# A change to a kernel

A Trainium2 kernel in Tile. Each change is traced through the code before it is run; then its result is given, and at the end why.

## The inputs

From the reference program:

~~~python
D_MODEL = 1024
BATCH = 1
SEQ = 1024
DEPTH = 1
DEC_BATCH = 1
DEC_SEQ = 32
PAST_LEN = 2048
CHUNK = 64
A_HEADS = 16
A_KV_HEADS = 2
A_HEAD_DIM = 64
A_GROUP = A_HEADS // A_KV_HEADS
WINDOW = 128
WIN_CHUNKS = WINDOW // CHUNK
A_Q_W = A_HEADS * A_HEAD_DIM
A_KV_W = A_KV_HEADS * A_HEAD_DIM
NUM_BUCKETS = 32
MAX_DISTANCE = 128
B_HEADS = 8
B_KEY_DIM = 128
B_VAL_DIM = D_MODEL // B_HEADS
B_KEY_W = B_HEADS * B_KEY_DIM
B_VAL_W = B_HEADS * B_VAL_DIM
D_FF = 2816
CONV_W = 3
PLE_DIM = 256
EPS = 1e-6
NEG_INF = -1e30
_SPLIT_SIZES = (A_Q_W, A_KV_W, A_KV_W, B_KEY_W, B_KEY_W, B_VAL_W, B_VAL_W, D_MODEL, D_MODEL)
IN_COLS = sum(_SPLIT_SIZES)
SPLIT_POINTS = tuple(int(s) for s in np.cumsum(_SPLIT_SIZES)[:-1])
kernel_name = "hybrid_swa_hgrn2_convffn_stream_step"
_drawn_inputs = setup_inputs
def setup_inputs(seed: int = 0) -> dict:
    key = jax.random.key(seed)
    ks = jax.random.split(key, 32)
    f32 = jnp.float32
    def nrm(k, shape, scale):
        return jax.random.normal(k, shape, f32) * scale
    def gain(k, shape):
        return 1.0 + 0.05 * jax.random.normal(k, shape, f32)
    w_cache = min(WINDOW, PAST_LEN)
    return {
        "x_prompt": nrm(ks[0], (BATCH, SEQ, D_MODEL), 1.0),
        "x_sample": nrm(ks[1], (DEC_BATCH, DEC_SEQ, D_MODEL), 1.0),
        "cache_win_k": nrm(ks[2], (DEPTH, DEC_BATCH, w_cache, A_KV_HEADS, A_HEAD_DIM), 1.0),
        "cache_win_v": nrm(ks[3], (DEPTH, DEC_BATCH, w_cache, A_KV_HEADS, A_HEAD_DIM), 1.0),
        "state_hgrn": nrm(ks[4], (DEPTH, DEC_BATCH, B_HEADS, B_KEY_DIM, B_VAL_DIM), 0.5),
        "cache_ffn_conv": nrm(ks[5], (DEPTH, DEC_BATCH, CONV_W - 1, D_FF), 1.0),
        "p_prompt": nrm(ks[6], (DEPTH, BATCH, SEQ, PLE_DIM), 1.0),
        "p_sample": nrm(ks[7], (DEPTH, DEC_BATCH, DEC_SEQ, PLE_DIM), 1.0),
        "rel_bias_table": nrm(ks[8], (NUM_BUCKETS, A_HEADS), 0.5),
        "lb_logits": nrm(ks[9], (DEPTH + 1, B_KEY_W), 0.5),
        "g_pre_mix": gain(ks[10], (DEPTH, D_MODEL)),
        "w_in": nrm(ks[11], (DEPTH, D_MODEL, IN_COLS), D_MODEL ** -0.5),
        "attn_sinks": nrm(ks[12], (DEPTH, A_HEADS), 0.5),
        "g_hgrn_out": gain(ks[13], (DEPTH, B_VAL_DIM)),
        "w_br_a": nrm(ks[14], (DEPTH, A_Q_W, D_MODEL), A_Q_W ** -0.5),
        "w_br_b": nrm(ks[15], (DEPTH, B_VAL_W, D_MODEL), B_VAL_W ** -0.5),
        "w_out": nrm(ks[16], (DEPTH, D_MODEL, D_MODEL), D_MODEL ** -0.5),
        "g_post_mix": gain(ks[17], (DEPTH, D_MODEL)),
        "g_pre_ffn": gain(ks[18], (DEPTH, D_MODEL)),
        "w_up": nrm(ks[19], (DEPTH, D_MODEL, 2 * D_FF), D_MODEL ** -0.5),
        "w_conv": nrm(ks[20], (DEPTH, CONV_W, D_FF), CONV_W ** -0.5),
        "b_conv": nrm(ks[21], (DEPTH, D_FF), 0.02),
        "w_down": nrm(ks[22], (DEPTH, D_FF, D_MODEL), D_FF ** -0.5),
        "g_post_ffn": gain(ks[23], (DEPTH, D_MODEL)),
        "w_ple": nrm(ks[24], (DEPTH, PLE_DIM, D_MODEL), PLE_DIM ** -0.5),
        "w_ple_gate": nrm(ks[25], (DEPTH, D_MODEL, D_MODEL), D_MODEL ** -0.5),
    }
def setup_inputs(seed=0):
    import zlib
    import numpy as np
    out = dict(_drawn_inputs(seed))
    spreads = {}
    factors = {'attn_sinks': 8.0, 'b_conv': 4.99}
    for name, (base, spread) in spreads.items():
        noise = np.random.default_rng([zlib.crc32(name.encode()), seed]).standard_normal(out[name].shape)
        drawn = base * np.exp(spread * noise) if base else spread * noise
        out[name] = __import__('jax').numpy.asarray(drawn.astype(out[name].dtype))
    for name, factor in factors.items():
        out[name] = (out[name] * factor).astype(out[name].dtype)
    return out
~~~

## The kernel

This version passes the check below. Parts that the changes do not touch are left out, as marked.

~~~python
from contextlib import ExitStack
import numpy as np
import concourse.bass as bass
import concourse.tile as tile
from concourse import mybir
from concourse.masks import make_identity
from concourse._compat import with_exitstack
F32 = mybir.dt.float32
F32R = mybir.dt.float32r
I32 = mybir.dt.int32
AF = mybir.ActivationFunctionType
ALU = mybir.AluOpType
AX = mybir.AxisListType
P = 128
# ... lines 15 to 51 left out
):
# ... lines 53 to 55 left out
    wp = ctx.enter_context(tc.tile_pool(name="wp", bufs=1, side="left"))
    lctx = ExitStack()
    lp = lctx.enter_context(tc.tile_pool(name="lp", bufs=1, side="left"))
    dp = ctx.enter_context(tc.tile_pool(name="dp", bufs=1, space=bass.MemoryType.DRAM))
# ... lines 60 to 63 left out
    def right(name, bufs=1):
        return tc.tile_pool(name=name, bufs=bufs, side="right", reuse_waits="tile")
    dma, gdma = nc.sync.dma_start, nc.gpsimd.dma_start
    V, S, G, E = nc.vector, nc.scalar, nc.gpsimd, nc.tensor
# ... lines 68 to 89 left out
    rb_d = dp.tile([16, 24, 384], F32, name="rb_d")
# ... lines 91 to 139 left out
        raws.append(raw or wp.tile([P, kt, n], F32, tag="wr", name=nm("wr"), bufs=2))
# ... lines 141 to 170 left out
    def rsqrt(pool, out, v, n, bufs=2):
# ... lines 172 to 191 left out
    pp = pctx.enter_context(tc.tile_pool(name="pp", bufs=1, space=PSUM))
# ... lines 193 to 239 left out
    def norm_rows(rs, tiles, out):
        n, r = sum(m_ for _, m_ in tiles), max(m_ for _, m_ in tiles)
        t = tr_bank()
        for i, (c, m_) in enumerate(tiles):
            E.matmul(t[:, c:c + m_], rs[:r, i:i + 1].to_broadcast([r, P]), ident[:r, :m_],
# ... lines 245 to 251 left out
    with right("ap") as ap:
# ... lines 253 to 262 left out
                                op=ALU.subtract)
                V.tensor_copy(K2[i][z, c:c + n], K2[i][a, c:c + n].bitcast(F32))
        def k_spread(src, c, n):
            kh = lp.tile([P, GMAX], F32R, tag="gt", name=nm("kh"), bufs=2)
            kl = lp.tile([P, GMAX], F32R, tag="gt", name=nm("kl"), bufs=2)
            split(kh[:, :n], kl[:, :n], src)
            for i in range(2):
                a = slice(64 * i, 64 * i + 64)
                for z in (slice(0, 64), slice(64, 128)):
                    for K, part in ((K1, kh), (K2, kl)):
                        for q_, c_, o_, n_ in c:
                            q_(K[i][z, c_:c_ + n_].bitcast(F32), part[a, o_:o_ + n_].bitcast(F32))
        def v_parts(src, rows, n):
            s = src.rearrange("p (g d) -> p g d", g=2)
            S.copy(Vs[:rows, n, :, 0, :], s)
            V.tensor_tensor(Vs[:rows, n, :, 1, :], s, Vs[:rows, n, :, 0, :].bitcast(F32),
                            op=ALU.subtract)
        def flat(t):
            return t[0, 0].rearrange("t g d -> t (g d)")
        def k_out(g, b):
            o, n = GR[g]
            kt_ = ap.tile([P, GMAX], F32, tag="kt", name=nm("kt"), bufs=2)
            S.copy(kt_[:, :n], b[:, :n])
            if g < 2:
                k_spread(kt_[:, :n], ((dma, o, 0, n),), n)
                return
            k_spread(kt_[:, :n], ((dma, o, 0, 256), (gdma, 1152, SO, 32)), n)
            def rows(c, m_, dst):
                t = tr_bank()
                E.transpose(t[:m_, 0:P], kt_[:, c:c + m_], ident[:])
                kr = ap.tile([P, P], F32, tag="kr", name=nm("kr"), bufs=2)
                S.copy(kr[:m_], t[:m_, 0:P])
                dma(flat(dst), kr[:m_])
            for a in ((P, P, o_pk), (SO, 32, o_sk)):
                k_rows.append(lambda a=a: rows(*a))
        k_rows, v_rows = [], []
        def v_out(g, b):
            n = GR[g][1]
            tag, bufs = (("kt", 2), ("qa", 4), ("qb", 4))[g]
            vt = ap.tile([P, GMAX], F32, tag=tag, name=nm("vt"), bufs=bufs)
            S.copy(vt[:, :n], b[:, :n])
            def rows(i, c, m_, smp):
                t = tr_bank()
                E.transpose(t[:m_, 0:P], vt[:, c:c + m_], ident[:])
                v_parts(t[:m_, 0:P], m_, 9 if smp else 3 * g + i)
                if g == 2 and i > 0:
                    vr = ap.tile([P, P], F32, tag="kr", name=nm("vr"), bufs=2)
                    S.copy(vr[:m_], t[:m_, 0:P])
                    dma(flat(o_sv if smp else o_pv), vr[:m_])
            for i, tile_ in enumerate(token_tiles(g)):
                v_rows.append(lambda i=i, t=tile_: rows(i, *t))
        def cache_load():
            for src in (cache_win_k, cache_win_v):
                cached.append(ap.tile([P, P], F32, tag="ck", name="ckv", bufs=2))
                dma(cached[-1][:], flat(src))
        cached = []
        def cache_parts():
            ck, cv_ = cached
            t = tr_bank()
            E.transpose(t[:, 0:P], ck[:], ident[:])
            kt_ = ap.tile([P, GMAX], F32, tag="kt", name="ckt", bufs=2)
            S.copy(kt_[:, 0:P], t[:, 0:P])
            k_parts(kt_[:, 0:P], 1024, P)
            v_parts(cv_[:], P, 8)
        actx = ExitStack()
        qs, biases, yas, probs, o8 = {}, {}, {}, {}, {}
        def q_out(i):
            def out(g, b):
                n = GR[g][1]
                qa = ap.tile([P, 384], F32R, tag="qa", name=nm("qa"), bufs=4)
                qb = ap.tile([P, 384], F32R, tag="qb", name=nm("qb"), bufs=4)
                if g == 2:
                    G.memset(qa[:, n + 32:384].bitcast(F32), 0.0)
                S.mul(qa[0:64, :n], b[0:64, :n], -0.125)
                V.scalar_tensor_tensor(qa[64:128, :n], b[0:64, :n], -0.125, qa[0:64, :n].bitcast(F32),
                                       op0=ALU.mult, op1=ALU.subtract)
                S.mul(qb[64:128, :n], b[64:128, :n], -0.125)
                V.scalar_tensor_tensor(qb[0:64, :n], b[64:128, :n], -0.125,
                                       qb[64:128, :n].bitcast(F32), op0=ALU.mult, op1=ALU.subtract)
                if g == 2:
# ... lines 343 to 349 stand in the diff
                row = rb_d[2 * i + h]
                src = bass.AP(tensor=row.tensor, offset=row.offset + 127,
                              ap=[[368, 8], [383, 16], [1, 256]])
                dma(bias[:, h, :], src)
            G.memset(bias[0:64, :, 192:256], BIG)
            G.memset(bias[64:128, :, 0:64], BIG)
            biases[i] = bias
        def bias_load8(i):
            bias8 = aq.tile([64, 160], F32, tag="bias8", name=nm("bias8"), bufs=1)
            for h in range(2):
                row = rb_d[2 * i + h]
                src = bass.AP(tensor=row.tensor, offset=row.offset + 127,
                              ap=[[368, 2], [383, 16], [1, 160]])
                dma(bias8[32 * h:32 * h + 32, :], src)
            biases[i, 8] = bias8
            yas[i] = aq.tile([P, T], F32, tag="ya", name=nm("ya"), bufs=2)
        def span(j):
            if j == 8:
                return 32, 1024, 160, 0, ((8, 0, P), (9, P, 32))
            if j == 0:
                return P, 0, P, P, ((0, P, P),)
            return P, (j - 1) * P, 256, 0, ((j - 1, 0, P), (j, P, P))
        def scores8(i):
            s, q, kv, m_ = s_bank(), qs[i, 2][0], i // 4, 64
            E.matmul(s[:, 0:160], q[:, SO:SO + P], K1[kv][:, 1024:1184], start=True, stop=False)
            E.matmul(s[:, 0:160], q[:, SO:SO + P], K2[kv][:, 1024:1184], start=False, stop=True)
            st = aq.tile([P, 2, 2], F32, tag="st", name=nm("st"), bufs=4)
            mx, tot = st[:m_, 0, 0:1], st[:m_, 1, 0:1]
            G.tensor_copy(sc8[:m_, 160:161], nsink8[:m_, i:i + 1])
            V.tensor_tensor_reduce(out=sc8[:m_, 0:160], in0=s[:m_, 0:160], in1=biases[i, 8][:],
                                   scale=1.0, scalar=nsink8[:m_, i:i + 1], op0=ALU.add,
                                   op1=ALU.min, accum_out=mx)
            S.activation(sc8[:m_, 0:161], sc8[:m_, 0:161], AF.Exp, bias=mx, scale=-1.0,
                         accum_out=tot)
            V.reciprocal(tot, tot)
            V.tensor_scalar(sc8[:m_, 0:160], sc8[:m_, 0:160], tot, None, op0=ALU.mult)
        def scores(i, j):
            if j == 8:
                scores8(i)
                return
            m_, k0, nk, b0, tl = span(j)
            e_ = b0 + nk
            g, c = (2, SO) if j == 8 else (j // 3, (j % 3) * P)
            kv, bias = i // 4, biases[i]
            s = s_bank()
            for h, q in enumerate(qs[i, g]):
                o = s[:, h * 256 + b0:h * 256 + e_]
                E.matmul(o, q[:, c:c + P], K1[kv][:, k0:k0 + nk], start=True, stop=False)
                E.matmul(o, q[:, c:c + P], K2[kv][:, k0:k0 + nk], start=False, stop=True)
            sc = aq.tile([P, 2, 260], F32, tag="sc", name=nm("sc"), bufs=5)
            st = aq.tile([P, 2, 2], F32, tag="st", name=nm("st"), bufs=4)
            G.tensor_copy(sc[:m_, :, e_], nsink[:m_, 2 * i:2 * i + 2])
            for h in range(2):
                V.tensor_tensor_reduce(
                    out=sc[:m_, h, b0:e_], in0=s[:m_, h * 256 + b0:h * 256 + e_],
                    in1=bias[:m_, h, b0:e_], scale=1.0, scalar=nsink[:m_, 2 * i + h:2 * i + h + 1],
                    op0=ALU.add, op1=ALU.min, accum_out=st[:m_, 0, h:h + 1])
            for h in range(2):
                S.activation(sc[:m_, h, b0:e_ + 1], sc[:m_, h, b0:e_ + 1], AF.Exp,
                             bias=st[:m_, 0, h:h + 1], scale=-1.0, accum_out=st[:m_, 1, h:h + 1])
            V.reciprocal(st[:m_, 1, :], st[:m_, 1, :])
            V.tensor_scalar(sc[:m_, 0, b0:e_], sc[:m_, 0, b0:e_], st[:m_, 1, 0:1], None, op0=ALU.mult)
            if i:
                S.mul(sc[:m_, 1, b0:e_], sc[:m_, 1, b0:e_], st[:m_, 1, 1:2])
            else:
                V.tensor_scalar(sc[:m_, 1, b0:e_], sc[:m_, 1, b0:e_], st[:m_, 1, 1:2], None, op0=ALU.mult)
            probs[i, j] = sc
        def turn(i, j):
            m_, k0, nk, b0, tl = span(j)
            sc = probs.get((i, j))
            ph = aq.tile([P, 2, 2 * P], F32R, tag="ph", name=nm("ph"), bufs=4)
            pl = aq.tile([P, 2, 2 * P], F32R, tag="pl", name=nm("pl"), bufs=4)
            t = mm_bank() if j in (2, 6) else tr_bank()
            n = 2 * len(tl) * m_
            ph, pl = (x[:].rearrange("p a b -> p (a b)")[:, :n] for x in (ph, pl))
            if j == 8:
                for a in range(2):
                    E.transpose(t[:, a * P:(a + 1) * P], sc8[:, a * P:(a + 1) * P], ident[:])
                split(*(x.rearrange("p (a b) -> p a b", b=64) for x in (ph, pl)),
                      t[:, 0:2 * P].rearrange("p (a b) -> p a b", b=P)[:, :, :64])
# ... lines 430 to 482 left out
        def step(f, *a):
            with behind(E, V, S):
                f(*a)
        with tc.tile_pool(name="np", bufs=1, side="right", reuse_waits="tile") as np_:
            def load_tile(xt, g, n):
                t = np_.tile([P, D], F32, tag="x", name=nm("x"), bufs=8)
                rows = load_x(t, g, n, x_prompt, x_sample)
                xt.append((t, rows))
                if rows < P:
                    G.memset(t[32:64], 0.0)
                    G.memset(t[64:P], 0.0)
            def sums_tile(g):
                ss = np_.tile([P, 3], F32, tag="ss", name=nm("ss"), bufs=3)
# ... lines 496 to 498 left out
            def square(g, n):
                t, rows = xt[g][n]
                sq = np_.tile([P, D], mybir.dt.bfloat16, tag="sq", name=nm("sq"), bufs=1)
                S.activation(sq[:rows], t[:rows], AF.Square, accum_out=ss[g][:rows, n:n + 1])
            def root(g):
                v, y, t, r, q = (x[:] for x in (ss[g], *(
                    np_.tile([P, 3], F32, tag=f"n{i}", name=nm("n"), bufs=3) for i in range(4))))
                V.tensor_scalar(v, v, 1.0 / D, EPS, op0=ALU.mult, op1=ALU.add)
                S.activation(y, v, AF.Sqrt)
                V.reciprocal(y, y)
                V.scalar_tensor_tensor(t, y, -0.5, y, op0=ALU.mult, op1=ALU.mult)
                V.tensor_tensor(t, t, v, op=ALU.mult)
                V.scalar_tensor_tensor(r, t, 1.5, y, op0=ALU.add, op1=ALU.mult)
                V.tensor_tensor(q, v, r, op=ALU.mult)
                rs.append(r)
                roots.append(q)
            def scale(e, g, n, cols=slice(0, D)):
                t, rows = xt[g][n]
                z = t[:rows, cols]
                if e is S:
                    S.mul(z, z, rs[g][:rows, n:n + 1])
                else:
                    V.tensor_scalar(z, z, rs[g][:rows, n:n + 1], None, op0=ALU.mult)
            def root_rows(g):
                sr.append(np_.tile([P, GMAX], F32, tag="rb", name=nm("rb"), bufs=2))
                norm_rows(roots[g], row_tiles(g), sr[g][:, :GR[g][1]])
            def turn_(g, k, b):
                hb[g, k] = b
                for n, (t, rows) in enumerate(xt[g]):
                    E.transpose(b[:, n * P:(n + 1) * P], t[:, k * P:(k + 1) * P], ident[:])
            def h_part(g, k):
                split(La[g][k], Lb[g][k], hb[g, k][:, :GR[g][1]], g_pre[:, k:k + 1])
            def x_store(g, k):
                o, n_ = GR[g]
                xc = np_.tile([P, GMAX], F32, tag="xc", name=nm("xc"), bufs=4)
                V.tensor_tensor(xc[:, :n_], hb.pop((g, k))[:, :n_], sr[g][:, :n_], op=ALU.mult)
                dma(xt_d[:, k, o:o + n_], xc[:, :n_])
            def vector_rows():
                g0 = np_.tile([8, P], F32, name="g0rows")
                gdma(g0[:], g_pre_mix.rearrange("o (r p) -> (o r) p", p=P))
                gv = np_.tile([85, P], F32, name="gvrows")
                for r, a, n in ((0, g_post_mix, 8), (8, g_pre_ffn, 8), (16, g_post_ffn, 8),
                                (24, lb_logits, 16)):
                    gdma(gv[r:r + n], a.rearrange("o (r p) -> (o r) p", p=P))
                gdma(gv[40:41], g_hgrn_out)
                cv = np_.tile([88, P], F32, name="cvrows")
                gdma(cv[0:66], w_conv[0].rearrange("j (r p) -> (j r) p", p=P))
                gdma(cv[66:88], b_conv.rearrange("o (r p) -> (o r) p", p=P))
                gdma(gv[41:85], cache_ffn_conv[0, 0].rearrange("j (r p) -> (j r) p", p=P))
                gdma(tb[:], rel_bias_table)
                gdma(oh[:], buckets)
                return ((g0, 8, ((gvec[:, 0:8], 0, 8),)),
                        (gv, 85, ((gvec[:, 8:49], 0, 41), (cach[:], 41, 85))),
                        (cv, 88, ((cvec[:], 0, 88),)))
            def vectors(rows):
                for src, n, parts in rows:
                    b = tr_bank()
                    E.transpose(b[:, :n], src[:], ident[:n, :n])
                    for dst, lo, hi in parts:
                        V.tensor_copy(dst, b[:, lo:hi])
            def derived():
                l0, l1 = gvec[:, 32:40], gvec[:, 40:48]
                e = np_.tile([P, 2, 8], F32, name="lbe")
                m = np_.tile([P, 8], F32, name="lbm")
                V.tensor_tensor(m[:], l0, l1, op=ALU.max)
                V.tensor_tensor(e[:, 0, :], l0, m[:], op=ALU.subtract)
                V.tensor_tensor(e[:, 1, :], l1, m[:], op=ALU.subtract)
                S.activation(e[:], e[:], AF.Exp)
                V.tensor_tensor(m[:], e[:, 0, :], e[:, 1, :], op=ALU.add)
                V.reciprocal(m[:], m[:])
                V.tensor_tensor(m[:], e[:, 0, :], m[:], op=ALU.mult)
                V.tensor_scalar(c0[:], m[:], 0.5, 0.5, op0=ALU.mult, op1=ALU.add)
                V.tensor_scalar(c1[:], m[:], -0.5, 0.5, op0=ALU.mult, op1=ALU.add)
                V.tensor_scalar(mc1[:], m[:], 0.5, -0.5, op0=ALU.mult, op1=ALU.add)
                V.tensor_scalar(gph[:], g_post, 0.5, None, op0=ALU.mult)
                V.tensor_scalar(ghh[:], gvec[:, 48:49], 0.5, None, op0=ALU.mult)
                cm = np_.tile([P, P], F32, name="cm")
                G.memset(cm[:], -1.0)
                G.affine_select(out=cm[:], in_=cm[:], pattern=[[1, P]], compare_op=ALU.is_ge,
                                fill=0.0, base=0, channel_multiplier=-1)
                V.tensor_copy(cmask[:], cm[:])
                G.memset(Vs[:, 9].bitcast(F32), 0.0)
                gdma(nsink[:], attn_sinks.to_broadcast([P, 16]))
# ... lines 582 to 595 stand in the diff
                load_raw()
            for n in range(3):
                load_tile(xt[1], 1, n)
            load_raw(raw2)
            for n in range(2):
                load_tile(xt[2], 2, n)
            ss = [sums_tile(g) for g in range(3)]
            def warm(n, x=None):
                b = tr_bank()
                for i in range(n):
                    E.transpose(b[:, 0:P], (ident if x is None else x)[:, 0:P], ident[:])
            def weight():
                t = [wp.tile([P, KT, P], F32R, tag="wb", name=nm(s), bufs=8) for s in ("wh", "wl")]
                ready.append(tuple(t))
                ws.append(ready[-1])
                used[0] += 1
            def w_hi(i, z=slice(0, KT)):
                S.copy(ws[i][0][:, z], raws[i][:, z])
            def w_lo(i, z=slice(0, KT)):
                V.tensor_tensor(ws[i][1][:, z], raws[i][:, z], ws[i][0][:, z].bitcast(F32),
                                op=ALU.subtract)
            acc = {}
            def part(g, *ik):
                for i, k in ik:
                    if (g, i) not in acc:
                        acc[g, i] = mm_bank()
                    product(acc[g, i][:, :GR[g][1]], ws[i], ALL, La[g], Lb[g], KS[k:k + 1],
                            k == 0, k == KT - 1)
            def column(g, k, b):
                step(turn_, g, k, b)
                step(h_part, g, k)
            hs = {}
            def first_h(k):
                h = hs[k] = ap.tile([P, GMAX], F32, tag="qb", name=nm("h"), bufs=4)
                V.scalar_tensor_tensor(h[:], hb[0, k][:, :GMAX], g_pre[:, k:k + 1], sr[0][:],
                                       op0=ALU.mult, op1=ALU.mult)
                S.copy(La[0][k], h[:])
            def first_l(k):
                V.tensor_tensor(Lb[0][k], hs[k][:], La[0][k].bitcast(F32), op=ALU.subtract)
            def first_x(k):
                xc = np_.tile([P, GMAX], F32, tag="xc", name=nm("xc"), bufs=4)
                S.copy(xc[:], hb.pop((0, k))[:, :GMAX])
                dma(xt_d[:, k, 0:GMAX], xc[:])
            first = np_.tile([P, 1], F32, name="first")
            S.activation(first[:], ones[:], AF.Sqrt)
            with behind(V):
                warm(12)
            square(0, 0)
            step(square, 0, 1)
            step(vectors, rows[:1])
            step(square, 0, 2)
            xb = [mm_bank(), mm_bank(), s_bank(), s_bank(), o_bank()]
            for k in range(5):
                step(turn_, 0, k, xb[k])
            step(root, 0)
            for _ in range(3):
                weight()
            step(w_hi, 0)
            sr.append(np_.tile([P, GMAX], F32, tag="rb", name=nm("rb"), bufs=2))
            step(norm_rows, rs[0], row_tiles(0), sr[0][:])
            step(turn_, 0, 5, tr_bank())
            step(warm, 10)
            step(w_lo, 0)
            step(first_h, 0)
            step(first_h, 1)
            step(first_l, 0)
            step(part, 0, (0, 0))
            step(first_x, 0)
            step(first_h, 2)
            step(first_l, 1)
            step(part, 0, (0, 1))
            step(w_hi, 1)
            step(first_h, 3)
            step(first_l, 2)
            step(part, 0, (0, 2))
            step(w_lo, 1)
            step(first_x, 1)
            step(square, 1, 0)
            step(first_h, 4)
            step(first_l, 3)
            step(part, 0, (0, 3), (1, 0))
            step(turn_, 0, 6, tr_bank())
            step(first_x, 2)
            step(first_h, 5)
            step(first_l, 4)
            step(part, 0, (1, 1), (0, 4), (1, 2))
            step(turn_, 0, 7, s_bank())
            step(first_h, 6)
            step(first_l, 5)
            step(square, 1, 1)
            step(part, 0, (1, 3), (0, 5), (1, 4))
            step(first_h, 7)
            step(first_l, 6)
            step(w_hi, 2)
            step(part, 0, (0, 6), (1, 5))
            step(first_l, 7)
            step(first_x, 3)
            step(w_lo, 2)
            step(part, 0, (1, 6), (0, 7), (1, 7))
            step(square, 1, 2)
            step(first_x, 4)
            step(part, 0, *((2, k) for k in range(2)))
            load_tile(xt[2], 2, 2)
            step(root, 1)
            for e, n in ((S, 0), (V, 1), (V, 2)):
                step(scale, e, 1, n)
            step(part, 0, *((2, k) for k in range(2, 4)))
            step(first_x, 5)
            step(k_out, 0, acc[0, 0])
            step(turn_, 1, 0, s_bank())
            step(turn_, 1, 1, o_bank())
            step(part, 0, *((2, k) for k in range(4, 6)))
            step(h_part, 1, 0)
            step(h_part, 1, 1)
            step(first_x, 6)
            step(v_out, 0, acc[0, 1])
            step(root_rows, 1)
            step(part, 0, *((2, k) for k in range(6, 8)))
            step(first_x, 7)
            step(turn_, 1, 2, tr_bank())
            step(part, 1, (0, 0), (0, 1))
            step(q_out(0), 0, acc[0, 2])
            step(h_part, 1, 2)
            step(x_store, 1, 0)
            step(turn_, 1, 3, s_bank())
            load_raw()
            La.append(ltile("La", 2))
            Lb.append(ltile("Lb", 2))
            step(part, 1, (1, 0), (1, 1))
            step(h_part, 1, 3)
            step(x_store, 1, 1)
            step(turn_, 1, 4, s_bank())
            step(part, 1, (2, 0), (2, 1))
            for k in range(2, 8):
                if k < 6:
                    step(h_part, 1, k + 2)
                    step(x_store, 1, k)
                if k < 5:
                    step(turn_, 1, k + 3, (o_bank, tr_bank, tr_bank)[k - 2]())
                step(part, 1, *((i, k) for i in range(3)))
                if k < 5:
# ... lines 737 to 742 stand in the diff
                    step(root, 2)
                    for e, n in ((S, 0), (V, 1), (S, 2)):
                        step(scale, e, 2, n)
                if k == 6:
                    step(turn_, 2, 0, s_bank())
                    step(turn_, 2, 1, s_bank())
                    step(h_part, 2, 0)
                    step(h_part, 2, 1)
            step(root_rows, 2)
            for k in range(6, 8):
                step(x_store, 1, k)
            bk = (o_bank, tr_bank, tr_bank, s_bank, s_bank, o_bank)
            for k in range(8):
                if k < 6:
                    step(turn_, 2, k + 2, bk[k]())
# ... lines 758 to 764 stand in the diff
        bias_load(0)
        sc8 = aq.tile([P, 2 * P], F32, name="sc8")
        G.memset(sc8[:], 0.0)
        nsink8 = aq.tile([64, 8], F32, name="nsink8")
        for h in range(2):
            z = slice(32 * h, 32 * h + 32)
            G.tensor_copy(nsink8[z], nsink[z].rearrange("p (i h) -> p i h", h=2)[:, :, h])
        for b, out in zip(banks[1], outs):
            out(1, b)
        blocks, small = [(lambda w=w: w, 2, out) for w, out in zip(ws, outs)], {}
        H_AT = (1, 2, 4, 5)
        of_gates = [b for n in range(N_A) for b in unit(gate_out(GATES[n][0]))]
        for i in range(8):
            lo_ = 2 * len(blocks) if i else 0
            q = unit(q_out(i + 1)) if i < 7 else []
            g = [of_gates.pop(0) for _ in range(G_AT[i])]
            blocks += g + q if i == 0 else q + g
            hi_ = 2 * len(blocks) - (4 if i == 7 else 0)
            if i == 0:
                rows_at = [lambda n=n: v_rows[n]() for n in range(9)] + [cache_parts]
                rows_at += [lambda n=n: k_rows[n]() for n in range(2)]
                for m, f in zip((0, 0, 1, *range(2, 20)), rows_at):
                    on = (E, S, V) if f is cache_parts else (E,)
                    small.setdefault(m, []).append(lambda f=f, on=on: pinned(f, *on))
                for m in (1, 3):
                    small.setdefault(m, []).append(lambda: pinned(load_next, S, V))
                small.setdefault(28, []).append(lambda: lo_by.__setitem__(0, "dma"))
            small.setdefault(lo_ + (4 if i < 7 else 0), []).insert(0, lambda i=i: bias_load8(i))
            if i < 7:
                small.setdefault(lo_ + 2, []).insert(0, lambda i=i: bias_load(i + 1))
            if i in H_AT:
                sums = h_sums(H_AT.index(i))
                next(sums)
                for m in range(4):
                    small.setdefault(lo_ + 2 * m + 1, []).append(
                        lambda sums=sums: pinned(lambda: next(sums), V))
            for j in range(9):
                at = lo_ + (hi_ - lo_) * j // 9
                small.setdefault(at, []).append(lambda i=i, j=j: scores(i, j))
                small.setdefault(at + 3, []).append(lambda i=i, j=j: turn(i, j))
                if j % 2 or j == 8:
                    js = (8,) if j == 8 else (j - 1, j)
                    small.setdefault(at + (5 if j == 8 else 5), []).append(lambda i=i, js=js: values(i, js))
        stream(blocks, small)
        actx.close()
        lo_by[0] = "vector"
    bctx = ExitStack()
    tp = bctx.enter_context(right("tp"))
    TH, TL = [], []
    for j in range(4):
        TH.append(tp.tile([P, 4, 384], F32R, name=f"TH{j}"))
        TL.append(tp.tile([P, 4, 384], F32R, name=f"TL{j}"))
        dma(TL[j][:].bitcast(F32), t_d[j][:])
    def t_split(j):
        for k in (0, 2):
            src = TL[j][:, k:k + 2, :].bitcast(F32)
            S.copy(TH[j][:, k:k + 2, :], src)
            V.tensor_tensor(TL[j][:, k:k + 2, :], src, TH[j][:, k:k + 2, :].bitcast(F32),
                            op=ALU.subtract)
    def rows4(t):
        return [t[:, k, :] for k in range(4)]
    SX = {0: (La[0][0:4], Lb[0][0:4]), 1: (rows4(TH[0]), rows4(TL[0])),
          2: (La[0][4:8], Lb[0][4:8]), 3: (rows4(TH[1]), rows4(TL[1])),
          4: (rows4(TH[2]), rows4(TL[2])), 6: (rows4(TH[3]), rows4(TL[3])),
          7: (La[1][4:8], Lb[1][4:8])}
    GX = {0: (La[2][0:4], Lb[2][0:4]), 2: (La[2][4:8], Lb[2][4:8]),
          5: (La[2][0:4], Lb[2][0:4]), 6: (La[2][4:8], Lb[2][4:8])}
    G_AFTER = {3: N_A + 1, 7: N_A + 3}
    assert N_A + 5 == 14
    BU, unit_at = [], {}
    for h in range(8):
        unit_at[h] = len(BU)
        BU += [(1280 + h * P, 2304 + h * P), (3328 + h * P, 4352 + h * P)]
        if h in G_AFTER:
            BU.append(tuple(GATES[G_AFTER[h] + a][1] for a in range(2)))
    NB = len(BU)
    raw_b, ready_b, gens_b, n_b = {}, [], {}, [0]
    def b_raw(u):
        raw_b[u] = []
        for c in BU[u]:
# ... lines 845 to 860 left out
        V.tensor_tensor(s1, a21, a22, op=ALU.add)
        V.tensor_tensor(s3, a11, a21, op=ALU.add)
        V.tensor_tensor(a11, a11, s1, op=ALU.add)
# ... lines 864 to 867 left out
        V.tensor_tensor(a12, a12, a11, op=ALU.add)
# ... lines 869 to 895 left out
    with right("bp") as bp:
        def bt(tag, cols, bufs, dt=F32):
# ... lines 898 to 902 left out
        G.memset(resets[:], 1.0)
        G.memset(resets[:].rearrange("p (b c) -> p b c", c=64)[:, :, 0:1], 0.0)
        vk_s, am_s = (bp.tile([P, P], F32, name=nm("z")) for _ in range(2))
        for t in (vk_s, am_s):
            G.memset(t[:], 0.0)
        HD = [{} for _ in range(8)]
        ahead_b = 3
        def unit_pieces(u, f1_dest, f1, f2_dest, f2):
# ... lines 911 to 950 left out
            def g1a():
                c["G"] = bank(pb, "G", 1)
                cl("G", 0, True)()
            def g2a():
                c["G"] = bank(pb, "G", 1)
                cl("G", 5, True)()
            return [(st("X", 0, True), e0), (g1a, None), (st("Y", 1, True), e2),
                    (st("X", 2), lambda: f1(0, b("X"))), (cl("G", 2), lambda: f1(2, b("G", 288))),
                    (st("Y", 3), e5), (st("Z", 4, True), e6), (g2a, None), (st("Y", 6), e8),
                    (cl("G", 6), lambda: f2(2, b("G", 288))), (st("Z", 7), e10)]
# ... lines 961 to 1017 left out
        def factors(h, g):
# ... lines 1019 to 1026 left out
            if g == 2:
                for t in (d1, d["tq", g]):
                    G.memset(t[:, n:GMAX], 0.0)
            c3 = cb_[:, :e_].rearrange("p (a b) -> p a b", b=64)
            V.tensor_tensor(d1[:, :e_].rearrange("p (a b) -> p a b", b=64), c3,
                            c3[:, :, 32:33].to_broadcast([P, 2 * nt, 64]), op=ALU.subtract)
# ... lines 1033 to 1036 left out
            V.tensor_tensor(c4[:, :, 1, :], c4[:, :, 1, :],
                            c4[:, :, 0, 63:64].to_broadcast([P, nt, 64]), op=ALU.add)
            q3 = qx[:, :nt * 192].rearrange("p (t c) -> p t c", c=192)
            t3 = tq[:, :e_].rearrange("p (t c) -> p t c", c=P)
            V.tensor_tensor(q3[:, :, P:192], c4[:, :, 1, :],
                            c4[:, :, 0, 32:33].to_broadcast([P, nt, 64]), op=ALU.subtract)
            c2 = cb_[:, :e_].rearrange("p (t c) -> p t c", c=P)
            V.tensor_tensor(ke[:, :e_].rearrange("p (t c) -> p t c", c=P),
                            c2[:, :, P - 1:P].to_broadcast([P, nt, P]), c2, op=ALU.subtract)
# ... lines 1046 to 1067 left out
        def k_turn(h, g):
# ... lines 1069 to 1072 left out
            for i, (c, m_, smp) in enumerate(token_tiles(g)):
                if smp:
                    G.tensor_copy(ke[:, c + m_:c + 2 * m_], d.pop("vt_s"))
# ... lines 1076 to 1079 left out
            if g == 2:
                S.copy(kk[:32, 2, :], t[:32, 2 * P:3 * P])
                S.copy(vk_s[:32], t[32:64, 2 * P:3 * P])
                G.memset(kk[32:64, 2, :], 0.0)
                G.memset(kk[64:P, 2, :], 0.0)
# ... lines 1085 to 1226 left out
    with right("mp") as mp:
# ... lines 1228 to 1236 left out
        lq = ctx.enter_context(
            tc.tile_pool(name="lq", bufs=1, side="left", reuse_waits="tile"))
        pt = ctx.enter_context(
            tc.tile_pool(name="pt", bufs=1, space=PSUM, reuse_waits="tile"))
        qctx = ExitStack()
        pq = qctx.enter_context(
            tc.tile_pool(name="pq", bufs=1, space=PSUM, reuse_waits="tile"))
# ... lines 1244 to 1361 left out
    def x1_sum(g, i):
# ... lines 1363 to 1365 left out
        V.tensor_tensor(zz, zz, rb.unsqueeze(1).to_broadcast([P, 4, H]), op=ALU.mult)
# ... lines 1367 to 1395 left out
        V.tensor_tensor(a, a, b, op=ALU.add)
# ... lines 1397 to 1402 left out
        at = where[p][j]
# ... lines 1404 to 1413 left out
        V.tensor_tensor(b11, b11, b12, op=ALU.subtract)
        V.tensor_tensor(b12, b12, b22, op=ALU.subtract)
        yield
        part(6, b22)
        V.tensor_tensor(b22, b22, b11, op=ALU.add)
# ... lines 1419 to 1421 left out
        V.tensor_tensor(b21, b21, b22, op=ALU.subtract)
# ... lines 1423 to 1458 left out
    def unit_parts(u, s1, place, out):
# ... lines 1460 to 1466 left out
        adder = V if u < 1 else G
# ... lines 1468 to 1481 left out
        return wp.tile([P, 2, 4, P], F32R, tag="wb", name=nm("wt"), bufs=8)
# ... lines 1483 to 1485 left out
        bufs = [page(lq, 6 + i, [P, 2, 2, 4, P], "pw") for i in range(2)]
# ... lines 1487 to 1586 left out
        V.tensor_tensor(a, a, b, op=ALU.subtract)
# ... lines 1588 to 1593 left out
    at(6, rows, 1, on=(E,))
    at(9, rows, 0, on=(E,))
# ... lines 1596 to 1599 left out
    at(15, op_part, 1, 0, b11, on=(S,))
    at(16, op_part, 1, 2, b21, on=(S,))
    at(18, minus, b11, b12)
    at(21, op_part, 1, 6, b22, on=(S,))
    at(21, minus, b12, b22)
    at(21, lambda: V.tensor_tensor(b22, b22, b11, op=ALU.add))
    at(23, op_part, 1, 1, b22, on=(S,))
    at(23, minus, b21, b22)
    at(25, op_part, 1, 3, b12, on=(S,))
# ... lines 1609 to 1656 left out
    def up_unit(u):
        X, Y, Z = (pf.tile([P, 2, 512], F32, tag="st", name=nm("st"), bufs=3) for _ in range(3))
        ab = fp.tile([P, 4 + T], F32, tag="ab", name=nm("ab"), bufs=2)
        G.memset(ab[:, 0:2], 0.0)
# ... lines 1661 to 1911 left out
~~~

## The check

Each version is built for the chip and then run in the instruction-level simulator with its race detector on. The run must end, and the outputs must be finite and agree with the reference within bounds. A version can fail by a data race, a semaphore race, a deadlock, NaN or inf, wrong values, a read of memory that it has not written, or a refusal by the build. The simulator fills memory that was never written with NaN and refuses most reads of bytes that still belong to an earlier tile. Tile gives a tile its slot at its first write; tiles of one tag take their slots in the order in which the code first writes them, while other ready work may be reordered; a deadlock over slots is found when the kernel is built.

## Change 1, to the kernel above

~~~diff
--- before.py
+++ after.py
@@ -343,7 +343,7 @@
                     G.tensor_copy(qa[:, n:n + 32], qb[:, SO:n].bitcast(F32))
                 qs[i, g] = (qa, qb)
             return out
-        nrb = ap.tile([16, 384], F32, name="nrb")
+        nrb = ap.tile([P, 384], F32, name="nrb")
         def bias_load(i):
             bias = aq.tile([P, 2, 256], F32, tag="bias", name=nm("bias"), bufs=2)
             for h in range(2):
@@ -582,14 +582,18 @@
                 V.tensor_scalar(nsink[:], nsink[:], -1.0, None, op0=ALU.mult)
             def bias_rows():
                 b = tr_bank()
-                E.matmul(b[:16, :384], tb[:], oh[:], start=True, stop=True)
-                V.tensor_scalar(nrb[:], b[:16, :384], -1.0, None, op0=ALU.mult)
-                dma(rb_d[:], nrb[:].unsqueeze(1).to_broadcast([16, 24, 384]))
+                E.matmul(b[:, :384], tb8[:], oh[:], start=True, stop=True)
+                V.tensor_scalar(nrb[:], b[:, :384], -1.0, None, op0=ALU.mult)
+                dma(rb_d.rearrange("h (r j) c -> (h r) j c", j=3),
+                    nrb[:].unsqueeze(1).to_broadcast([P, 3, 384]))
             outs = (k_out, v_out, q_out(0))
             xt, rs, roots, sr, hb, ws = ([], [], []), [], [], [], {}, []
             tb = np_.tile([32, 16], F32, name="tb")
+            tb8 = np_.tile([32, P], F32, name="tb8")
             oh = np_.tile([32, 384], F32, name="oh")
             rows = vector_rows()
+            G.tensor_copy(tb8[:].rearrange("p (h r) -> p h r", r=8),
+                          tb[:].unsqueeze(2).to_broadcast([32, 16, 8]))
             for n in range(3):
                 load_tile(xt[0], 0, n)
             for _ in range(2):
@@ -737,6 +741,8 @@
                     step(square, 2, k - 2)
                 if k == 3:
                     load_raw()
+                if k == 2:
+                    step(bias_rows)
                 if k == 7:
                     pinned(cache_load, nc.sync)
                 if k == 5:
@@ -758,7 +764,6 @@
                     step(h_part, 2, k + 2)
                 step(x_store, 2, k)
             step(vectors, rows[1:])
-            step(bias_rows)
             step(derived)
             banks = [None, [acc[1, i] for i in range(3)]]
         aq = actx.enter_context(right("aq"))
~~~

### Trace

1. Hunks in order.
 - `nrb` in pool `ap` goes from `[16, 384]` to `[P, 384]`.
 - `bias_rows` uses `tb8` as stationary operand, writes 128 PSUM partitions of a `tr_bank()`, negates all 128 into `nrb`, and stores to `rb_d` through a regrouped view with a 3-fold broadcast.
 - A new tile `tb8` `[32, P]` in `np_` is filled by one `G.tensor_copy` after `vector_rows()`.
 - `step(bias_rows)` is added at `k == 2` of the `range(2, 8)` loop.
 - The call between `step(vectors, rows[1:])` and `step(derived)` goes.

2. Space for `nrb`. Does eight times the rows cost more SBUF? A tile with fewer partitions reserves its bytes on all 128 anyway, so 384 × 4 = 1536 bytes per partition stays 1536. Nothing grows here.

3. Space for `tb8`: 128 × 4 = 512 bytes per partition in `np_`, held beside `tb` and `oh` until that pool closes. The full total needs tiles in the omitted lines, such as the `La`/`Lb` allocations, so it cannot be formed. The growth is small; a residual doubt about space remains.

4. Contents of `tb8`. Its view `"p (h r) -> p h r"` with r=8 gives `[32, 16, 8]`; the source `tb[:].unsqueeze(2).to_broadcast([32, 16, 8])` has the same shape. Column 0 gets `tb[:, 0]`, column 7 `tb[:, 0]`, column 8 `tb[:, 1]`, column 67 (h=8, r=3) `tb[:, 8]`, column 127 `tb[:, 15]`. All 128 columns of 32 partitions are written.
 Could the copy run before `tb` arrives? `gdma(tb[:], rel_bias_table)` is inside `vector_rows()`, and `rows = vector_rows()` is called on the line before the copy. Tile therefore records read-after-write on `tb` and inserts the DMA wait. The name `tb` is assigned before that call, and `tb8` long before `bias_rows` runs, so the closures resolve.

5. Is the copy legal on GpSimd? Both operands are F32 in SBUF, with dim 0 stepping one partition and a zero-step last dim on the input. There is no PSUM operand. Each Q7 core reads and writes its own partitions, and the bytes it reads came from a DMA, so the cross-core hazard between consecutive Pool instructions does not arise.
 What does it do to the Pool queue? It sits behind the `gdma` issues in `vector_rows`, and it waits only for one of them. None of those loads depends on a later Pool instruction. The memsets in `load_tile(xt[2], 2, 2)` are delayed at most.

6. Matmul: `E.matmul(b[:, :384], tb8[:], oh[:], start=True, stop=True)`. K=32, stationary columns 128, moving columns 384. Output is 128 × 384 fp32, 1536 bytes, inside one 2 KiB bank. The result is `tb8.T @ oh`, so row h·8+r is head h's 384 values, formerly row h.
 Could the wider output damage another accumulation? The Trainium skill says a `first_mm` write clears bits over the whole bank in every quadrant written, now four quadrants rather than one. The bank is a fresh tile from `tr_bank()`, and two live tiles do not share a bank. The running groups `part(1, ...)` live in `acc[1, i]` from `mm_bank()`. They keep their bits.

7. Bank rotation. The definition of `tr_bank` is in omitted lines, so its buffer count is not printed; one and two slots are tried.
 Order of `tr` users around the insertion: `root_rows(1)`, `turn_(1, 2, tr_bank())`, then `bias_rows` at k=2, `turn_(1, 6, ...)` at k=3, `turn_(1, 7, ...)` at k=4, `root_rows(2)`.
 With two slots A/B: root_rows A, (1,2) B, bias A, (1,6) B, (1,7) A, root_rows(2) B. Bias needs A after `norm_rows` was evacuated, long before. (1,6) needs B after `x_store(1, 2)`, which pops `hb[1, 2]` at k=2, earlier in the code than `bias_rows`. (1,7) needs A after the `V.tensor_scalar` of bias, also earlier. `root_rows(2)` needs B after `x_store(1, 6)`, at k=6−2 for `h_part` and after the loop for the store.

8. That last phrase needs correction. In the loop `x_store(1, k)` is under `if k < 6`, so `x_store(1, 6)` is in the `range(6, 8)` loop, which comes after `step(root_rows, 2)`.
 Is this a cycle? With only two slots, `root_rows(2)` would follow (1,6) and (1,7), both still live, and the V order would place their stores later. Without the insertion, the last three allocations are the same (1,6), (1,7), root_rows(2), and these conflict over two slots whatever the phase. The passing version therefore must have either three or more slots or omitted lines that relax this; a two-slot model is contradicted by it.
 Three slots: root_rows(1) A, (1,2) B, bias C, (1,6) A, (1,7) B, root_rows(2) C. C is free once bias is evacuated at k=2; A and B were released by the evacuation of root_rows(1) and by `x_store(1, 2)`. The following `tr_bank()` for `turn_(2, 3, ...)` takes A after `x_store(1, 6)`, which precedes it, and the next takes B after `x_store(1, 7)`, which precedes it too. Each slot's last reader precedes its next writer in code order, so `behind(E, V, S)` is consistent with the slot waits.

9. Are the engine waits free of a loop? The added E matmul needs `oh` (a `gdma`), `tb8` (G) and the bank. V needs the matmul. The sync DMA needs V. Nothing among these needs the later `load_raw()` at k=3, or a later x store. The sync queue stalls briefly at most.

10. `V.tensor_scalar(nrb[:], b[:, :384], -1.0, None, op0=ALU.mult)`: one PSUM input, 128 × 384 on both sides, SBUF output fp32. It is legal, and all of `nrb` is written before the store reads it.

11. The store. `rb_d` is `[16, 24, 384]`; `"h (r j) c -> (h r) j c"` with j=3 gives r=8. Head stride 24·384 = 9216, r stride 3·384 = 1152, and 8·1152 = 9216, so `(h r)` merges into one step of 1152. The view is `[128, 3, 384]`, equal to the broadcast source shape.
 Partition 0 writes head 0 copies 0–2; partition 7 copies 21–23; partition 8 head 1 copies 0–2; partition 67 head 8 copies 9–11; partition 127 head 15 copies 21–23. Each of the 384 rows is named once, with head h's value. Repetition exists only on the source side, which the Trainium skill permits, and partitions are reached through dim 0. There are 384 runs of 1536 bytes, far below the per-engine descriptor limit.
 The view is taken on `rb_d` directly rather than `rb_d[:]`; tensors offer `rearrange`, so only a slight doubt stays.

12. Readers of `rb_d`. `bias_load` starts at 127 and reaches 127 + 7·368 + 15·383 + 255 = 8703, below 9216. `bias_load8` reaches 127 + 368 + 5745 + 159 = 6399. Both stay within one head's bytes. They are traced after the store, `bias_load(0)` only after `np_` closes, and read the same DRAM tile through `row.tensor`, so the completion wait follows from the tracked dependency.

13. The removed call. `derived` reads `gvec` from `vectors` and writes `c0`, `c1`, `nsink`; it takes nothing from `bias_rows`. `oh` and `tb8` die with `np_`, after the matmul.

14. Weighing. Values, bytes and orders all close. The riskiest new access is the regrouped DRAM store, closed by the 8·1152 = 9216 stride match and the full coverage of `tb8`. What is left is the unformed SBUF total and the unprinted bank counts. The forecast is that the version passes.

Verdict before the run: it passes the check (chance of passing: 88 in 100).

### Result

The version passed the check.

## Why change 1 passed

A near version deadlocked:

~~~text
DeadlockException: Deadlock detected!
Tile wr_197_1071 (needed by I-1072, InstDMACopy from kernel.py::141) is waiting for a slot of tag 'wr' of pool 'wp' (bufs=2); all of that tag's slots are held by wr_104_618, wr_89_549.
Tile tr_108_640 (needed by I-641, InstMatmult from kernel.py::585) is waiting for a slot of tag 'tr' of pool 'pp' (bufs=2); all of that tag's slots are held by tr_102_603, tr_106_625.
If the tiles on a line above must be live at the same time, raise bufs= for their tag or give some of them another tag.
  line 1914, in kernel: nc = build([(n, a.shape) for n, a in named.items()])
  line 1907, in build: with tile.TileContext(nc) as tc:
~~~

From that version to this one:

~~~diff
--- before.py
+++ after.py
@@ -742,5 +742,5 @@
                 if k == 3:
                     load_raw()
-                if k == 4:
+                if k == 2:
                     step(bias_rows)
                 if k == 7:
~~~

The easiest place to break was the moment `bias_rows` takes a `tr` bank. The message says that tag has two slots.

At `k == 2` both earlier users are already finished in code order. `root_rows(1)` was evacuated before the loop. The bank of `step(turn_, 1, 2, tr_bank())` is last read by `step(x_store, 1, k)`, which stands above the call in the same trip. The bias matmul gets a slot, `V.tensor_scalar(nrb[:], ...)` empties it, and only then do trips 3 and 4 put `turn_(1, 6)` and `turn_(1, 7)` into `tr`.

The near version calls it at `k == 4`, after both. Its matmul (I-641) waits while `tr_102_603` and `tr_106_625` hold both slots; with two slots these are those two turns, the last `tr` tiles first written before it. Their last readers are the `x_store` calls after the loop, whose `V.tensor_tensor` the `behind(E, V, S)` of `step` (its body is left out) keeps after the bias `V.tensor_scalar`, which needs the waiting matmul: a cycle. The `wr` line is likely a consequence, since that load waits on weights used later.

The rule, that a tag's next tile needs the last reader of its slot to be reachable first, comes from the message and the code's order. Tile refused the near version while building, so nothing of it reached a chip.

The trace in hindsight. Step 7 decided it: with two slots, bias follows `norm_rows` in A, and `x_store(1, 2)` precedes the call.

Step 8 is false in "a two-slot model is contradicted by it": the message gives `bufs=2` for `tr`. Also false is "these conflict over two slots whatever the phase". `x_store` issues only V and a DMA, so it can free a slot while `root_rows(2)`'s matmul waits, provided that `norm_rows` does not evacuate its bank on V; this is likely, its lines are left out. The three-slot walk that follows describes no real layout, and its conclusion "Each slot's last reader precedes its next writer in code order" is false for two slots: `root_rows(2)` stands before `x_store(1, 6)`. Step 7 also says that one slot is tried, but only two are walked there.

Step 9's "Nothing among these needs" a later x store holds at `k == 2`, though it would not at `k == 4`. Steps 3 and 7 rested on left-out lines; the pass settles the space doubt and `rb_d.rearrange`.

To carry over. When a step that takes a bank from a tag with few slots is moved within an ordered schedule, list the tiles holding that tag's slots at the new place and check that at least one of them has its last access reachable without the moved step: neither needing, directly or through other work, the moved step's matmul or evacuation, nor queued on any engine behind them.
